# A change to a kernel

A Trainium2 kernel in Tile. Each change is traced through the code before it is run; then its result is given, and at the end why.

## The inputs

From the reference program:

~~~python
D_MODEL = 1024
BATCH = 1
SEQ = 1024
DEPTH = 1
N_M = 4
HD_M = 128
MW = N_M * HD_M
MLSTM_CHUNK = 128
CONV_W = 5
N_A = 4
HD_A = 64
AW = N_A * 2 * HD_A
D_MIX = MW + AW
Q_BLOCK = 128
REL_BUCKETS = 32
REL_MAX_DIST = 128
D_FF = 4 * D_MODEL
EPS = 1e-6
C_QK_M = 0
C_V_M = 2 * MW
C_O_M = 3 * MW
C_G = 4 * MW
C_Q_A = C_G + 4 * N_M
C_K_A = C_Q_A + AW
C_V_A = C_K_A + AW
D_IN = C_V_A + AW
kernel_name = 'hybrid_mlstm_diffattn_block'
_drawn_inputs = setup_inputs
def setup_inputs(seed: int = 0) -> dict:
    key = jax.random.key(seed)
    ks = jax.random.split(key, 20)
    f32 = jnp.float32
    nrm = lambda k, s, sc: jax.random.normal(k, s, f32) * sc
    forget_base = jnp.array([0.0, 1.0, 0.0, 1.0], f32)[:, None] * jnp.linspace(3.0, 6.0, N_M, dtype=f32)[None, :]
    return {
        'x': nrm(ks[0], (BATCH, SEQ, D_MODEL), 1.0),
        'norm1_g': 1.0 + nrm(ks[1], (DEPTH, D_MODEL), 0.02),
        'w_in': nrm(ks[2], (DEPTH, D_MODEL, D_IN), D_MODEL ** -0.5),
        'conv_w': nrm(ks[3], (DEPTH, CONV_W, 2 * MW), CONV_W ** -0.5),
        'conv_b': nrm(ks[4], (DEPTH, 2 * MW), 0.01),
        'gate_b': forget_base[None] + nrm(ks[5], (DEPTH, 4, N_M), 0.1),
        'mlstm_norm_g': 1.0 + nrm(ks[6], (DEPTH, MW), 0.02),
        'q_norm_g': 1.0 + nrm(ks[7], (DEPTH, HD_A), 0.02),
        'k_norm_g': 1.0 + nrm(ks[8], (DEPTH, HD_A), 0.02),
        'lambdas': nrm(ks[9], (DEPTH, 4, HD_A), 0.1),
        'diff_norm_g': 1.0 + nrm(ks[10], (DEPTH, AW), 0.02),
        'rel_bias': nrm(ks[11], (REL_BUCKETS, N_A), 0.5),
        'w_out': nrm(ks[12], (DEPTH, D_MIX, D_MODEL), D_MIX ** -0.5),
        'norm2_g': 1.0 + nrm(ks[13], (DEPTH, D_MODEL), 0.02),
        'w_ff1': nrm(ks[14], (DEPTH, D_MODEL, D_FF), D_MODEL ** -0.5),
        'w_ff2': nrm(ks[15], (DEPTH, D_FF, D_MODEL), D_FF ** -0.5),
    }
def setup_inputs(seed=0):
    import zlib
    import numpy as np
    out = dict(_drawn_inputs(seed))
    spreads = {}
    factors = {'conv_b': 8.0,
     'mlstm_norm_g': 7.942,
     'q_norm_g': 5.437,
     'k_norm_g': 5.831,
     'lambdas': 5.165,
     'diff_norm_g': 5.466,
     'norm2_g': 3.322}
    for name, (base, spread) in spreads.items():
        noise = np.random.default_rng([zlib.crc32(name.encode()), seed]).standard_normal(out[name].shape)
        drawn = base * np.exp(spread * noise) if base else spread * noise
        out[name] = __import__('jax').numpy.asarray(drawn.astype(out[name].dtype))
    for name, factor in factors.items():
        out[name] = (out[name] * factor).astype(out[name].dtype)
    return out
~~~

## The kernel

This version passes the check below. Parts that the changes do not touch are left out, as marked.

~~~python
import heapq
import math
from contextlib import ExitStack, nullcontext
import concourse.bass as bass
import concourse.tile as tile
from concourse import mybir
from concourse._compat import with_exitstack
from concourse.masks import make_identity
F32 = mybir.dt.float32
F32R = mybir.dt.float32r
AF = mybir.ActivationFunctionType
ALU = mybir.AluOpType
# ... lines 13 to 16 left out
KT = D // P
NC = S // P
NH = 4
HB = 512
# ... lines 21 to 40 left out
class Plan:
    def __init__(self):
        self.jobs = []
    def job(self, how, reads, writes, due=None, behind=()):
        self.jobs.append([how, reads, writes, due, behind])
    def run(self):
        jobs, n = self.jobs, len(self.jobs)
        before = [set() for _ in jobs]
        after = [set() for _ in jobs]
# ... lines 50 to 76 left out
        latest, at, t = [None] * n, {}, 4.9
# ... lines 78 to 96 left out
        while left:
            best = []
            for i in left:
                if any(k not in end for k in before[i]):
                    continue
                for e, (c, f) in jobs[i][0].items():
                    ready = max([end[k][0] + (0.0 if end[k][1] == e else lag[end[k][1]]) for k in before[i]] + [0.0])
                    best.append((max(ready, free[e]), latest[i], i, e, c, f))
# ... lines 105 to 117 left out
            out.append((start, len(out), f))
# ... lines 119 to 121 left out
def hybrid_block_kernel(ctx: ExitStack, tc: tile.TileContext, xT, xR, w_v, w_k, w_c, w_va, w_qg, w_o, w_1, w_2, w_2q, vec, rel, outT):
# ... lines 123 to 152 left out
    def add_to(dst, src):
        nc.gpsimd.dma_start(dst, src, accum_op=ALU.add, max_dma_last_dim=4096)
# ... lines 155 to 215 left out
    wraw = w2ctx.enter_context(tc.tile_pool(reuse_waits="tile", name="wraw", bufs=1))
    for i in range(2):
        wraw.tile([P, 1056], F32, tag="raw", name=f"raw_first{i}", bufs=2)
    wraw.tile([P, 56], F32, name="between")
    wpools, wsize = [], (2176, 2176, 2176, 2048, 2176)
    for name, slots, ctx2 in (("wpool2", (0, 1), w2ctx), ("wpool3", (2, 3, 4), wctx)):
        wpools.append(ctx2.enter_context(tc.tile_pool(reuse_waits="tile", name=name, bufs=1)))
# ... lines 223 to 228 left out
    def w_tiles(name, n=1024):
        i = wturn[0] % (5 if len(wpools) == 2 else 2)
        wturn[0] += 1
        raw = wraw.tile([P, 1056], F32, tag="raw", name=f"raw_{name}", bufs=2)
        return *w_both(i, name, n), raw
    def wstage(name, lo_eng, n=1024):
        hi, lo, raw = w_tiles(name, n)
        def load(src, at, n):
            sl = slice(at, at + n)
            nc.sync.dma_start(raw[:, sl], src[:, sl])
            with issued():
                nc.scalar.activation(hi[:, sl], raw[:, sl], AF.Copy)
            lo_eng.tensor_tensor(lo[:, sl], raw[:, sl], hi[:, sl].bitcast(F32), op=ALU.subtract)
# ... lines 242 to 249 left out
    kgp = kgctx.enter_context(tc.tile_pool(reuse_waits="tile", name="kgp", bufs=1, side="right"))
# ... lines 251 to 255 left out
    with tc.tile_pool(reuse_waits="tile", name="ps0", bufs=1, space=PSUM) as ps0:
# ... lines 257 to 261 left out
        sub, add, mult = ALU.subtract, ALU.add, ALU.mult
        plan = Plan()
        job = plan.job
        def half(tag, name):
# ... lines 266 to 272 left out
        x12, x21 = ([half(f"{g}{j}", f"xt{g}{j}") for j in range(4)] for g in ("xc", "xb"))
# ... lines 274 to 277 left out
        stp.tile([P, 32], F32, name="above")
        hs = gp.tile([P, 4, HB], F32, tag="z1", name="hs")
        hs = [hs[:, j] for j in range(4)]
        kt = [wraw.tile([P, 1056], F32, tag="raw", name=f"raw_k{i}", bufs=2) for i in range(2)]
# ... lines 282 to 295 left out
        def add_in(reads, writes, dst, x, kb=512, behind=()):
            job({"POOL": (kb, lambda: nc.gpsimd.dma_start(dst(), x(), accum_op=add))}, reads + writes, writes, None, behind)
# ... lines 298 to 325 left out
        def split(dst, x, at, name, g=None, both=True):
# ... lines 327 to 342 left out
        W = {}
# ... lines 344 to 353 left out
        def wsplit2(name, slots, j, x, at, first=False):
# ... lines 355 to 362 left out
        def product(to, a, an, name, slots, start, stop, first=False):
# ... lines 364 to 449 left out
        def keep(t):
            if t == 0:
                u2.append(kgp.tile([P, 4, HB], F32, tag="z1", name="u2"))
# ... lines 453 to 475 left out
        def keep3(t):
            vr[4 + t] = half(f"xb{t}", f"vr{4 + t}")
# ... lines 478 to 507 left out
        def load_x21(j):
            x21b[j] = half(f"xc{j}", f"xtx{j}")
# ... lines 510 to 524 left out
        def query_load(i):
            raw = wraw.tile([P, 1056], F32, tag="raw", name=f"raw_qa{i}", bufs=2)
            raw = raw.rearrange("p (i n) -> p i n", i=2)
            nc.sync.dma_start(raw, w_qg[i].rearrange("p (i n) -> p i n", i=2))
            wqg[i] = [None, None, raw]
        for i, slot in enumerate((0, 1, 2, 4)):
# ... lines 531 to 612 left out
    clock, table, made = [0.0], [], []
    def when(t, f, *args):
        heapq.heappush(table, (t + moved.get(len(made), 0.0), len(made), f, args))
        made.append(t)
    def tick():
        clock[0] += 1
        while table and table[0][0] < clock[0]:
            _, _, f, args = heapq.heappop(table)
            f(*args)
    def proj(src, name):
        earlier.append(copied[0])
        whi, wlo = wsplit(src, name)
        p = psA.tile([P, S], F32, tag="pj", name=f"pj_{name}")
        for half in range(2):
            sl = slice(half * HB, (half + 1) * HB)
# ... lines 628 to 633 left out
    def head_norm(pool, src, z, t, name):
# ... lines 635 to 645 left out
        ends.append(lambda: nc.vector.tensor_tensor(z8, z8, ss[:, :, None].to_broadcast([P, 8, 64]), op=ALU.mult))
# ... lines 647 to 694 left out
    def key_norm(t):
# ... lines 696 to 708 left out
        ends.append(end)
# ... lines 710 to 746 left out
        for (rows, _), at in zip(dirs, (P - 1, 0)):
# ... lines 748 to 788 left out
        for (rows, _), at in zip(dirs, (P - 1, 0)):
# ... lines 790 to 807 left out
    kgp2 = zz2ctx.enter_context(tc.tile_pool(reuse_waits="tile", name="kgp2", bufs=1, side="right"))
# ... lines 809 to 811 left out
    zs.append(kgp2.tile([P, 4, HB], F32, name="z2"))
    z1 = gp.tile([P, 4, HB], F32, tag="z1", name="z1")
    pqa = {}
    for t in range(NC):
# ... lines 816 to 837 left out
        if t == 0:
            pending.append(head_turn(kgp2, "zz", 4, zs[0], 0, False))
        if t in (2, 3, 4, 5):
            distance_bias(t - 2, out.ins)
        if t == 4:
            pending.append(head_turn(kgp2, "zz", 4, zs[1], 1, False))
            pending.append(head_turn(kgp2, "zz", 4, zs[2], 0, True))
# ... lines 845 to 872 left out
    W, PJ = {}, {4: pj0}
    need = []
    for x in fill:
        if x < 8:
            need.append((begin_at[x], x))
# ... lines 878 to 883 left out
    def w_hi(x):
        hi, _, raw = W[x]
        act(hi[:, 0:1024], raw[:, 0:1024], AF.Copy)
    def w_lo(x):
        hi, lo, raw = W[x]
        nc.gpsimd.tensor_tensor(lo[:, 0:1024], raw[:, 0:1024], hi[:, 0:1024].bitcast(F32), op=ALU.subtract)
# ... lines 890 to 899 left out
    def g_room(h):
        raw = wraw.tile([P, 1056], F32, tag="raw", name=f"raw_o{h}", bufs=2)
        hi, lo = w_both(h, f"o{h}")
        gate_w[h][0] = hi, lo, raw
        nc.sync.dma_start(raw[:, 0:1024], w_c[8 + h])
    def g_hi(h):
        hi, _, raw = gate_w[h][0]
        act(hi[:, 0:1024], raw[:, 0:1024], AF.Copy)
    def g_lo(h):
        hi, lo, raw = gate_w[h][0]
        nc.vector.tensor_tensor(lo[:, 0:1024], raw[:, 0:1024], hi[:, 0:1024].bitcast(F32), op=ALU.subtract)
# ... lines 911 to 1083 left out
    for n, t in enumerate((0.3, 0.3, 0.3, 3.9, 3.9, 6.3, 6.3, 9.4)):
        heapq.heappush(table, (t, 10**6 + n, next, (gate_steps, None)))
# ... lines 1086 to 1109 left out
        for j, k, some in turn:
# ... lines 1111 to 1125 left out
    def columns(x):
        PJ[x] = p = psA.tile([P, S], F32, tag="pj", name=f"pj_c{x}")
        for half in range(2):
            sl = slice(half * HB, (half + 1) * HB)
# ... lines 1130 to 1140 left out
    while table:
# ... lines 1142 to 1158 left out
    for tag, bufs in (("pl", 2), ("pav", 1), ("pw", 1)):
# ... lines 1160 to 1163 left out
    for half in range(2):
        for h in range(NH):
            head = Item()
            for qi in range(4):
                it = Item()
                it.h, it.half, it.qi, it.qb, it.head = h, half, qi, 4 * half + qi, head
                items.append(it)
    def att_load(it):
        h, half, hd = it.h, it.half, it.head
        hd.q = tpool.tile([P, 2, HB], F32R, tag="q", name=f"q{half}{h}", bufs=2)
        nc.gpsimd.dma_start(hd.q, q_dram[h][half])
        hd.kk = tpool.tile([P, 2, S], F32R, tag="kk", name=f"kk{half}{h}", bufs=2)
        for g in range(2):
            nc.gpsimd.dma_start(hd.kk[:, :, g * HB : (g + 1) * HB], k_dram[h][g])
        hd.toe = tpool.tile([P, NTOE], F32, tag="toe", name=f"toe{half}{h}", bufs=2)
        first = h * 2048 + 128 * (4 - 4 * half)
        nc.sync.dma_start(hd.toe, bass.AP(tensor=bt_dram.tensor, offset=bt_dram.offset + first, ap=[[1, P], [1, NTOE]]))
    def att_load_v(it):
        h, half, hd = it.h, it.half, it.head
        hd.v = tpool.tile([P, NC, P], F32, tag="v", name=f"v{half}{h}", bufs=2)
# ... lines 1184 to 1220 left out
        it.ats[j2] = at = tpool.tile([P, HB], F32, tag="at", name=f"at{it.qb}{it.h}{j2}", bufs=4)
# ... lines 1222 to 1230 left out
        it.on = tpool.tile([P, P], F32, tag="on", name=f"on{it.qb}{it.h}", bufs=6)
# ... lines 1232 to 1238 left out
    def att_turn(items, V):
        h, half = items[0].h, items[0].half
        po = psB.tile([P, HB], F32, tag="pw" if (half, h) == (0, 2) else "pav", name=f"pt{half}{h}")
# ... lines 1242 to 1244 left out
    def att_hi(it, V):
        V["mv"] = mv = mix[it.half][NH + it.h].rearrange("p i (b t) -> p i b t", t=P)
# ... lines 1247 to 1252 left out
    def load_mix(half):
        for h in range(NH):
            mix[half][h] = opool.tile([P, 2, HB], F32R, tag=f"mix{h}", name=f"mix{half}{h}")
            nc.gpsimd.dma_start(mix[half][h], mx_dram[h][half])
    r2, acc = {}, {}
    def row_norms(half):
        pc = psF.tile([P, HB], F32, tag="q2", name=f"pr2{half}")
        for t in range(4):
            nc.tensor.matmul(pc[:, t : t + 1], acc[half][:, t * P : (t + 1) * P], ones[:, 0:1], start=True, stop=True)
        rc = mpool2.tile([P, 4], F32, tag="rc", name=f"rc2{half}")
# ... lines 1263 to 1265 left out
        p = psF.tile([P, HB], F32, tag="q3", name=f"pb2{half}")
        for t in range(4):
            nc.tensor.matmul(p[:, t * P : (t + 1) * P], rc[:, t : t + 1].to_broadcast([P, P]), ident, start=True, stop=True)
        r2[half] = mpool2.tile([P, HB], F32, tag=("v", "w")[half], name=f"r2{half}")
        nc.vector.tensor_copy(r2[half], p)
# ... lines 1271 to 1281 left out
    def split_ahead(tiles, src, lo_eng, t, pre, floor=-99.0):
        T = {}
# ... lines 1284 to 1288 left out
        def lo():
            h, l, raw = T[0]
            lo_eng.tensor_tensor(l[:, 0:1024], raw[:, 0:1024], h[:, 0:1024].bitcast(F32), op=ALU.subtract)
# ... lines 1292 to 1296 left out
    def gate_pieces():
        w_at = [A["PF"] + 4 * h * A["PS"] for h in range(NH)]
        for h in range(NH):
            T = gate_w[h] if h < 2 else split_ahead(lambda h=h: w_tiles(f"o{h}"), w_c[8 + h], nc.gpsimd, w_at[h], "P")
# ... lines 1301 to 1333 left out
    def swap():
# ... lines 1335 to 1338 left out
        ypool = ctx.enter_context(tc.tile_pool(reuse_waits="tile", name="ypool", bufs=1))
# ... lines 1340 to 1342 left out
        opool = cctx.enter_context(tc.tile_pool(reuse_waits="tile", name="opool", bufs=1))
# ... lines 1344 to 1346 left out
    def w_out(n, half=0):
        raw = opool.tile([P, 1024], F32, tag="raw", name=f"raw_wo{half}{n}", bufs=2)
        hi = opool.tile([P, 1024], F32R, tag="woh", name=f"hi_wo{half}{n}", bufs=3)
        return hi, opool.tile([P, 1024], F32R, tag="wol", name=f"lo_wo{half}{n}", bufs=3), raw
    def first_half():
        sl = slice(0, HB)
        for n in range(KT):
            t = A["OF"] + 2 * n * A["OS"]
            T = split_ahead(lambda n=n: w_out(n), w_o[n], nc.gpsimd, t, "O")
# ... lines 1356 to 1402 left out
    def push(x):
        heapq.heappush(table, x)
    def at_times(slots, transfers):
        for (f, *args), t in zip(transfers, slots):
            push((t, 10**6 + 200 + len(table), f, args))
# ... lines 1408 to 1415 left out
    when(A["SW"], swap)
    first_half()
    for n, it in enumerate(items):
        item_pieces(n, it)
    def h_part(V, n, first, end):
        if first == 0:
            V[0] = psum1(n)
        k_order = (4, 5, 6, 0, 1, 2, 3, 7)
        hi, lo, _ = V["w"][0]
        for j in range(first, end):
            k = k_order[j]
            kt = slice(k * P, (k + 1) * P)
            mm3(V[0], hi[:, kt], lo[:, kt], mix[1][k][:, 0], mix[1][k][:, 1], j == 0, j == KT - 1)
    def h_room(n):
        nc.sync.dma_start(y[1][n], xT[n][:, HB:])
    def h_add(V, n):
        nc.vector.tensor_tensor(y[1][n], V[0], y[1][n], op=ALU.add)
    def h_square(V, n):
        if n == 0:
            acc[1] = opool.tile([P, HB], F32, tag="yacc1", name="yacc1")
        V["sq"] = acc[1] if n == 0 else opool.tile([P, HB], F32, tag="ysq", name=f"ysq1{n}", bufs=1)
        nc.scalar.activation(V["sq"], y[1][n], AF.Square)
        nc.scalar.dma_start(y_dram[1][n], y[1][n])
    def h_sum(V, n):
        if n > 0:
            nc.vector.tensor_tensor(acc[1], acc[1], V["sq"], op=ALU.add)
    def psum1(n):
        if n < 2:
            return psB.tile([P, HB], F32, tag=("pw", "pa")[n], name=f"pw1{n}", bufs=n + 1)
        return psF.tile([P, HB], F32, tag=f"q{4 + n % 4}", name=f"pw1{n}")
    when(A["LM"], load_mix, 1)
    u = A["HS"]
    parts_at = {0: ((0, 0, 7), (3.5, 7, 8)), 1: ((1.75, 0, 4), (2.75, 4, 7), (3.75, 7, 8))}
    ends = {0: 3.75, 1: 4.0}
    for n in range(2, KT):
        parts_at[n] = ((2 * n, 0, 4), (2 * n + 1, 4, 8))
        ends[n] = 2 * n + 2.0
    def room_at(n):
        return A["HF"] + u * ends[n - 3] + 0.01 if n > 2 else -99.0
    for n in range(KT):
        t = A["HF"] + u * parts_at[n][0][0]
        V = {"w": split_ahead(lambda n=n: w_out(n, 1), w_o[n], nc.vector, t, "H", room_at(n))}
        for p, first, end in parts_at[n]:
            when(A["HF"] + u * p, h_part, V, n, first, end)
        t = A["HF"] + u * ends[n]
        when(max(t + A["HX"], A["S2"] + 0.02), h_room, n)
        when(t + A["HE"], h_add, V, n)
        if 1 <= n < 7:
            f, *args = coarse_sums("a6")[n - 1]
            push((t + A["HE"] + 0.005, 10**6 + 200 + len(table), add_with, (n, f, *args)))
        when(t + A["HQ"], h_square, V, n)
        when(t + A["HA"], h_sum, V, n)
    def run(until):
        while table and table[0][0] < until:
            _, _, f, args = heapq.heappop(table)
            f(*args)
    run(A["S2"])
    tpool.tile([P, 88], F32, name="above")
    bctx.close()
    mctx2, fctx = ExitStack(), ExitStack()
    mpool2 = mctx2.enter_context(tc.tile_pool(reuse_waits="tile", name="mpool2", bufs=1, side="right"))
    y1pool = mctx2.enter_context(tc.tile_pool(reuse_waits="tile", name="y1pool", bufs=1, side="right"))
    xctx = ExitStack()
    xpool = xctx.enter_context(tc.tile_pool(reuse_waits="tile", name="xpool", bufs=1, side="right"))
    yq.append([y1pool.tile([P, 2, HB], F32, tag=f"y1_{j}", name=f"y1_{j}") for j in range(KT // 2)])
    y.append([yq[1][n // 2][:, n % 2] for n in range(KT)])
    def parts(pool, name, shape, tag=None, bufs=1):
        return [pool.tile(shape, F32R, tag=f"{tag or name}{x}", name=f"{name}{x}", bufs=bufs) for x in "hl"]
    def cut_hi(dst, src, idx=slice(None)):
        nc.scalar.activation(dst[0][idx], src, AF.Copy)
    def cut_lo(dst, src, idx=slice(None)):
        nc.vector.tensor_tensor(dst[1][idx], src, dst[0][idx].bitcast(F32), op=ALU.subtract)
    def cut(*args):
        cut_hi(*args)
        cut_lo(*args)
    xf = {i: parts(xpool, f"x{i}", [P, 4, HB]) for i in (1, 2)}
    wa = [parts(mpool2, f"wa{i}", [P, 2, HB]) for i in range(2)]
    wb, we = (parts(mpool2, n, [P, 2, HB]) for n in ("wb", "we"))
    wd = [parts(mpool2, f"wd{i}", [P, HB]) for i in range(2)]
    raw_e, raw_o = {}, {}
    def load_e(c, again=False):
        raw_e[c] = mpool2.tile([P, 2, HB], F32, tag="re", name=f"re{c}{'b' if again else ''}", bufs=2)
        nc.sync.dma_start(raw_e[c].rearrange("p a b -> p (a b)"), w_1[2 * c])
    def load_o(c):
        if c % 2 == 0:
            raw_o[c] = mpool2.tile([P, 2, HB], F32, tag="ro", name=f"ro{c}")
        else:
            raw_o[c] = ypool.tile([P, 2, HB], F32, tag="y0_0", name=f"ro{c}")
        nc.sync.dma_start(raw_o[c].rearrange("p a b -> p (a b)"), w_1[2 * c + 1])
    def w_a(c):
        return (*wa, wb, we)[c] if c < 4 else wa[c % 2]
    def normed(l, j):
        for n in (2 * j, 2 * j + 1):
            nc.vector.scalar_tensor_tensor(y[l][n], y[l][n], g2[:, n : n + 1], r2[l], op0=ALU.mult, op1=ALU.mult)
    def block(k, l):
        return [yq[l][2 * k], yq[l][2 * k + 1]]
    def x_part(i, src, j):
        return xf[i], src[j], (slice(None), slice(2 * j, 2 * j + 2))
    psctx.close()
    psF = ctx.enter_context(tc.tile_pool(reuse_waits="tile", name="psF", bufs=1, space=PSUM))
    norms = row_norms(0)
    when(A["N0"], next, norms)
    when(A["N1"], next, norms, None)
    for j in range(4):
        t = A["XN"] + j * A["XD"]
        when(t, normed, 0, j)
        when(t + A["XH"], lambda a: cut_hi(*a), x_part(1 + j // 2, block(j // 2, 0), j % 2))
        when(t + A["XL"], lambda a: cut_lo(*a), x_part(1 + j // 2, block(j // 2, 0), j % 2))
        t = A["WN"] + j * A["WD"]
        when(A["RE"] if j < 2 else t - 2 * A["WD"] + A["WL"] + 0.01, load_e, j)
        when(t, lambda c: cut_hi(w_a(c), raw_e[c]), j)
        when(t + A["WL"], lambda c: cut_lo(w_a(c), raw_e[c]), j)
    run(1e9)
    order.close()
    cctx.close()
    x2pool = fctx.enter_context(tc.tile_pool(reuse_waits="tile", name="x2pool", bufs=1))
    xf |= {i: parts(x2pool, f"x{i}", [P, 4, HB]) for i in (3, 6, 5, 7, 4)}
    order = ctx.enter_context(ExitStack())
    order.enter_context(tc.manual_schedule())
    moved = {
        15: 0.182, 117: 0.641, 118: 0.463, 119: -0.067, 125: 0.086, 127: 2.061, 131: 1.462, 137: -0.345, 139: -0.54,
        147: -0.499, 159: -0.024, 403: 0.444, 404: 0.722, 405: 0.71, 406: 0.304, 417: -0.257, 418: -0.02,
        446: -0.049, 478: 0.543, 581: 0.182, 600: 0.109, 654: 0.417, 655: 0.138, 656: 0.274, 663: 0.859, 668: 0.021,
        670: -0.17, 677: 0.348, 682: 1.979,
    }
    table = []
    def when(t, f, *args):
        table.append((t + moved.get(len(table), 0.0), len(table), f, args))
    bank = {}
    def product(p, wf, wi, i, start, stop):
        for k in range(4):
            kt = slice(k * P, (k + 1) * P)
            wh, wl = (x[wi][:, kt] for x in wf)
            xh, xl = (x[:, k] for x in xf[i])
            go = start and k == 0
            nc.tensor.matmul(p, wh, xh, start=go, stop=False, skip_group_check=True)
            nc.tensor.matmul(p, wh, xl, start=False, stop=False, skip_group_check=True)
            nc.tensor.matmul(p, wl, xh, start=False, stop=stop and k == 3, skip_group_check=True)
    def psum(c, x):
        q = 4 * (c % 2) + x
        if x == 0 and c < N_FIRST:
            q = (0, 1, 4, 5, 6, 7)[c]
        bank[c, x] = psF.tile([P, HB], F32, tag=f"q{q}", name=f"m{c}_{x}")
        return bank[c, x]
    at = lambda i: (slice(None), i)
    ops = {
        1: lambda c: product(psum(c, 0), w_a(c), at(0), 1, True, True),
        2: lambda c: product(bank[c, 0], w_a(c), at(1), 2, False, True),
        6: lambda c: product(psum(c, 1), wb, at(0), 6, True, True),
        5: lambda c: product(psum(c, 2), we, at(1), 5, True, True),
        7: lambda c: product(psum(c, 3), we, at(0), 7, True, True),
        3: lambda c: product(bank[c, 2], wb, at(1), 3, False, True),
        4: lambda c: product(bank[c, 3], wd[c % 2], at(slice(None)), 4, False, True),
    }
    ends_at, begin = {}, {}
    for c in range(N_FIRST):
        when(max(2 * c - 1, 0), ops[1], c)
        ends_at[1, c] = max(2 * c, 1)
        t = min(2 * c + 2, 2 * N_FIRST - 1)
        when(t, ops[2], c)
        ends_at[2, c] = t + 1
    t = 2 * N_FIRST
    for c in range(N_PAIR):
        begin[c] = t
        last = (1, 6, 2, 5, 7, 3, 4)
        for i in (6, 5, 7, 3, 4) if c < N_FIRST else last if c == N_PAIR - 1 else (1, 6, 5, 7, 2, 3, 4):
            when(t, ops[i], c)
            t += 1
            ends_at[i, c] = t
    begin[N_PAIR] = T2 = t
    t1, tv, tw, sq1, sq2, gs1, gs2 = {}, {}, {}, {}, {}, {}, {}
    sub, add = ALU.subtract, ALU.add
    def mlp_tile(tag, c, bufs=1):
        return mpool2.tile([P, HB], F32, tag=tag, name=f"{tag}_{c}", bufs=bufs)
    def store(i, c, src, eng=nc.sync):
        eng.dma_start(g_dram[i - 1][c // 2][c % 2], src)
    def relu2(t, src=None, to=None):
        nc.scalar.activation(t, t if src is None else src, AF.Relu)
        nc.scalar.activation(t, t, AF.Square)
        if to is not None:
            store(*to, t, nc.scalar)
    def keep1(c):
        t1[c] = mlp_tile("x1", c, 2)
        nc.scalar.activation(t1[c], bank[c, 0], AF.Copy)
    def first_sq1(c):
        sq1[c] = mlp_tile("w" if c in (3, 5) else "v", f"s{c}")[:, None]
        relu2(sq1[c][:, 0], bank[c, 0], (1, c))
    def new_sq1(c):
        sq1[c] = y1pool.tile([P, 2, HB], F32, tag="y1_0", name=f"sq1_{c}")
    def s11(c):
        new_sq1(c)
        relu2(sq1[c][:, 0], bank[c, 0], (1, c))
    def again_x1(c):
        t1[c] = mlp_tile("x1", f"b{c}", 2)
        nc.sync.dma_start(t1[c], x_dram[c])
    def again_s11(c):
        new_sq1(c)
        nc.sync.dma_start(sq1[c][:, 0], g_dram[0][c // 2][c % 2])
    def make_v(c):
        tv[c] = mlp_tile("v", c)
        nc.vector.tensor_tensor(tv[c], bank[c, 1], t1[c], op=sub)
    def make_w(c):
        tw[c] = mlp_tile("w", c)
        nc.vector.tensor_tensor(tw[c], tv[c], bank[c, 2], op=sub)
    def c22(c):
        pool, tag = (ypool, "y0_1") if c in (1, 3, 5) else (y1pool, "y1_1")
        sq2[c] = pool.tile([P, 2, HB], F32, tag=tag, name=f"sq2_{c}")
        nc.vector.tensor_tensor(sq2[c][:, 1], tw[c], bank[c, 3], op=sub)
    def c12(c):
        nc.vector.tensor_tensor(sq1[c][:, 1], bank[c, 2], tv[c], op=sub)
    def c21(c):
        nc.vector.tensor_tensor(sq2[c][:, 0], tv[c], bank[c, 3], op=sub)
    def sums1(c):
        gs1[c] = y1pool.tile([P, 2, HB], F32, tag="y1_2", name=f"gs1_{c}")
        nc.vector.tensor_tensor(gs1[c][:, 0], sq2[c][:, 1], sq1[c][:, 1], op=sub)
        nc.vector.tensor_tensor(gs1[c][:, 1], sq1[c][:, 0], sq1[c][:, 1], op=sub)
    def sums2(c):
        gs2[c] = y1pool.tile([P, 2, HB], F32, tag="y1_3", name=f"gs2_{c}")
        nc.vector.tensor_tensor(gs2[c][:, 0], sq2[c][:, 1], gs1[c][:, 1], op=add)
    def sums3(c):
        nc.vector.tensor_tensor(gs2[c][:, 1], gs2[c][:, 0], sq2[c][:, 0], op=sub)
    for c in range(N_PAIR):
        e = {i: ends_at[i, c] + 0.01 for i in ops}
        when(e[1], keep1, c)
        if c < N_FIRST:
            when(e[1] + 0.6, lambda c: nc.sync.dma_start(x_dram[c], t1[c]), c)
            when(e[2], first_sq1, c)
            when(begin[c] - (0.6 if c > 0 else 2), again_x1, c)
            when(begin[c] + 1.2, again_s11, c)
        else:
            when(e[2], s11, c)
        when(e[6], make_v, c)
        when(e[5], make_w, c)
        when(e[7], c22, c)
        when(e[7] + 0.3, lambda c: relu2(sq2[c][:, 1], to=(3, c)), c)
        d = c == N_PAIR - 1
        late = 1.35 if d else 0
        when(e[3] + late, c12, c)
        when(e[3] + 0.3 + late, lambda c: relu2(sq1[c][:, 1]), c)
        when(e[4] + late, c21, c)
        when(e[4] + 0.3 + late, lambda c: relu2(sq2[c][:, 0], to=(2, c)), c)
        when(e[4] + (7.5 if d else 0.28), sums1, c)
        when(e[4] + (10.5 if d else 0.8), sums2, c)
        when(e[4] + (14 if d else 1.3 if c + 1 < N_FIRST else 1.4), sums3, c)
        for d, i, f in ((0.9, 7, lambda c: gs1[c][:, 0]), (0.95, 5, lambda c: gs1[c][:, 1]),
# ... lines 1661 to 1672 stand in the diff
        "d": lambda c: (wd[c % 2], raw_o[c][:, 1]),
        "u": lambda c: (wb, raw_e[c][:, 0], at(0)),
        "3": lambda c: (wb, raw_e[c][:, 1], at(1)),
        "e": lambda c: (we, raw_o[c]),
    }
    def when_cut(hi, lo, x, c):
        when(hi, lambda: cut_hi(*parts_of[x](c)))
        when(lo, lambda: cut_lo(*parts_of[x](c)))
    def when_sum(t, f, c):
        when(t, f, c)
    for n in range(1, N_PAIR):
        b = begin[n - 1]
        if n == 1:
            when_cut(b + 2.2, b + 2.5, "d", n)
            when(b + 2.5, sum_s, n)
            when(b + 2.6, sum_7, n)
            when(b + 3.1, sum_u, n)
            when_cut(b + 3.45, b + 4.3, "u", n)
            when(b + 4.4, sum_3, n)
            when_cut(b + 3.8, b + 5.35, "e", n)
            when_cut(b + 5.4, b + 5.9, "3", n)
        elif n <= N_FIRST:
            when_cut(b + 0.9, b + 1.55, "d", n)
            when(b + 1.6, sum_s, n)
            when(b + 2.3, sum_7, n)
            when(b + 2.31, sum_u, n)
            when_cut(b + 2.55, b + 2.8, "u", n)
            when(b + 3.3, sum_3, n)
            when_cut(b + 2.9, b + 3.55, "e", n)
            when_cut(b + 4.02, b + 4.25, "3", n)
        else:
            when_cut(b + 2.5, b + 3.3, "d", n)
            when(b + 3.35, sum_s, n)
            when(b + 4.3, sum_7, n)
            when(b + 4.35, sum_u, n)
            when(b + 4.4, sum_3, n)
            when_cut(b + 5.3, b + 5.6, "e", n)
            when_cut(b + 5.8, b + 6.2, "u", n)
            when_cut(b + 7.5, b + 8.1, "3", n)
        if n >= N_FIRST:
            when_cut(b + 1.5, b + 2.1, "a", n)
        if n + 2 < N_PAIR:
            when(begin[n] + (0.95 if n == 1 else -0.4 if n <= N_FIRST else 1.2), load_e, n + 2, n + 2 < N_FIRST)
            when(begin[n] + (0.95 if n == 1 else -0.8), load_o, n + 2)
# ... lines 1717 to 1722 stand in the diff
    for j, t in enumerate((2.4, 3.6, 4.1, 4.6)):
        when(t, normed, 1, j)
    when(0.1, load_e, 4)
    when(0.2, load_o, 0)
    when_cut(3.0, 3.2, "a", 4)
    when(3.1, load_e, 5)
    when_cut(5.0, 5.15, "a", 5)
    when(5.0, load_e, 0, True)
    when(7.0, load_e, 1, True)
    def when_x(hi, lo, i, src, j):
        when(hi, lambda: cut_hi(*x_part(i, src, j)))
        when(lo, lambda: cut_lo(*x_part(i, src, j)))
    for j in range(2):
        d = 0.45 * j
        when(5.6 + d, diff, b11, b11, b12, sub, j)
        when_x(5.1 + d, 6.5 + d, 3, b22, j)
        when(7.4 + d, diff, b12, b22, b12, sub, j)
        when(8.3 + d, diff, b22, b22, b11, add, j)
        when_x(8.9 + d, 9.2 + d, 6, b22, j)
        when_x(6.9 + d, 10.95 + d, 5, b11, j)
        when_x(9.9 + d, 12.9 + d, 7, b12, j)
        when(14.02 + 2 * d, diff, b21, b22, b21, sub, j)
        when_x(14.3 + 2 * d, 14.5 + 2 * d, 4, b21, j)
    when_cut(8.2, 10.05, "d", 0)
    when(10.1, sum_s, 0)
# ... lines 1748 to 1754 stand in the diff
    when(12.5, load_o, 2)
    when(13.2, load_e, 2, True)
    NJ = N_PAIR // 2
    P_ORDER = (1, 2, 7, 5, 6, 4, 3)
    U2 = 1.035
    steps = []
    coarse = [(one, 0, j) for one in (6, 7, 5) for j in range(NJ)]
    for two in (1, 2, 3, 4):
        if two == 1:
            steps += [coarse.pop(0)]
        for n, p in enumerate(P_ORDER):
            steps += [(two, p, q) for q in range(2)]
            if (two, n) not in ((2, 6), (3, 6), (4, 1), (4, 3), (4, 6)) and coarse:
                steps += [coarse.pop(0)]
    step_at, t = [], T2
    for i, p, _ in steps:
        step_at.append(t)
        t += U2 if p else 2
    step_at.append(t)
    nth, rank = {}, []
    for i, p, _ in steps:
        rank.append(nth.setdefault(p > 0, 0))
        nth[p > 0] += 1
    place = {x: s for s, x in enumerate(steps)}
    end_of = {i: step_at[max(s for s, x in enumerate(steps) if x[0] == i) + 1] for i in range(1, 8)}
    zpools = {}
    wide, zbx = {}, {}
    def open_za():
        xctx.close()
        zpools["a"] = mctx2.enter_context(tc.tile_pool(reuse_waits="tile", name="zapool", bufs=1, side="right"))
        wide[1] = [zpools["a"].tile([P, 4, 2, HB], F32, tag=f"A{q}", name=f"wide1{q}") for q in range(2)]
    def open_z():
        fctx.close()
        zpools["z"] = ctx.enter_context(tc.tile_pool(reuse_waits="tile", name="zpool", bufs=1))
        zp["w"].append(parts(zpools["z"], "zw", [P, 2, HB]))
        zp["g"].append(parts(zpools["z"], "zg", [P, 2, HB]))
    def add_row(x):
        table.append(x)
    copier[0] = nc.sync
    def pairs(first, each, what):
        for n, (copy, more) in enumerate(zip(*what)):
            for x, d in ((copy, -2.6), (more, 0)):
                table.append((first + each * n + d, 10**6 + len(table), x[0], x[1:]))
    pairs(44.2, 3.4, [coarse_sums(f"{x}6")[6:] + coarse_sums(f"{x}3") + coarse_sums(f"{x}5") for x in "ca"])
    when(ends_at[2, N_PAIR - 1], open_za)
    when(T2, open_z)
    zp = {"w": list(wa), "g": [we, wb]}
    def zparts(x, s):
        return zp[x][s % 3]
    def z_tile(name, tag, bufs=1, pool="z"):
        return zpools[pool].tile([P, 2, HB], F32, tag=tag, name=name, bufs=bufs)
    def four(x):
        return x.rearrange("p a b -> p (a b)").rearrange("p (j n) -> p j n", n=256)
    def open_wide(i):
        pool, tag = ("z", "B") if i in (2, 4) else ("a", "A")
        wide[i] = [zpools[pool].tile([P, 4, 2, HB], F32, tag=f"{tag}{q}", name=f"wide{i}{q}") for q in range(2)]
    def load_wide(i, j):
        nc.sync.dma_start(wide[i][j // 4][:, j % 4], g_dram[i - 1][j].rearrange("c p t -> p c t"))
    def load_half(i, j, th):
        sl = slice(th * 256, (th + 1) * 256)
        nc.sync.dma_start(wide[i][j // 4][:, j % 4, :, sl], g_dram[i - 1][j][:, :, sl].rearrange("c p t -> p c t"))
    def quarter(i, q, b, th):
        return wide[i][q][:, :, b, th * 256 : (th + 1) * 256]
    operand = {1: (0, 0), 2: (1, 0), 5: (0, 0), 6: (0, 0), 7: (0, 1), 3: (1, 1), 4: (0, 0)}
    def wide_sum(i, p, q):
        b11, b12, b21, b22 = (quarter(i, q, *x) for x in ((0, 0), (0, 1), (1, 0), (1, 1)))
        out, x, y, op = {5: (b11, b11, b12, sub), 6: (b11, b22, b11, add), 7: (b12, b22, b12, sub), 4: (b11, b11, b21, sub)}[p]
        nc.vector.tensor_tensor(out, x, y, op=op)
    zraw, graw = {}, {}
    held = {}
    def load_w(s):
        i, p, x = steps[s]
        if p == 1 and i in (1, 3) or s == 0:
            t = mpool2.tile([P, 2, HB], F32, tag="re" if s == 0 or x == 0 else "ro", name=f"zw{s}", bufs=2 if s == 0 or x == 0 else 1)
        elif p == 1:
            t = z_tile(f"zw{s}", "rc", 2)
        else:
            t = z_tile(f"zw{s}", "zt", 4)
        if p == 1:
            held[i, x] = t
# ... lines 1835 to 1839 left out
    def more_w(s):
# ... lines 1841 to 1843 left out
        nc.gpsimd.dma_start(four(zraw[s]), w2_fine(i, *{7: (1, 0), 6: (1, 1), 3: (0, 1), 5: (1, 0)}[p], q), accum_op=add)
# ... lines 1845 to 1897 left out
    def add_rest(d, row, half, k):
        for n in range(2):
            nc.gpsimd.dma_start(d[k][:, n], y_dram[half][4 * row + 2 * k + n], accum_op=add)
# ... lines 1901 to 1904 left out
    def out_pair(d, row, half, k):
        for n in range(2):
            nc.sync.dma_start(outT[4 * row + 2 * k + n][:, half * HB : (half + 1) * HB], d[k][:, n])
# ... lines 1908 to 2033 left out
    for _, _, f, args in sorted(table, key=lambda x: x[:2]):
        f(*args)
    mpool2.tile([P, 80], F32, name="above2")
    mctx2.close()
def _buckets():
# ... lines 2039 to 2042 left out
    for i in range(2047):
# ... lines 2044 to 2046 left out
        else:
            runs.append([b, i, i + 1])
    return runs
def kernel(x, norm1_g, w_in, conv_w, conv_b, gate_b, mlstm_norm_g, q_norm_g, k_norm_g, lambdas,
# ... lines 2051 to 2083 left out
    ins = {
# ... lines 2085 to 2092 left out
        "w_1": ctile(np.asarray(w_ff1)[0]),
# ... lines 2094 to 2100 left out
    for name, a in ins.items():
        arrays[f"in_{name}_dram"] = a
        args.append(nc.dram_tensor(f"in_{name}_dram", a.shape, mybir.dt.from_np(a.dtype), kind="ExternalInput").ap())
# ... lines 2104 to 2109 left out
~~~

## The check

Each version is built for the chip and then run in the instruction-level simulator with its race detector on. The run must end, and the outputs must be finite and agree with the reference within bounds. A version can fail by a data race, a semaphore race, a deadlock, NaN or inf, wrong values, a read of memory that it has not written, or a refusal by the build. The simulator fills memory that was never written with NaN and refuses most reads of bytes that still belong to an earlier tile. Tile gives a tile its slot at its first write; tiles of one tag take their slots in the order in which the code first writes them, while other ready work may be reordered; a deadlock over slots is found when the kernel is built.

## Change 1, to the kernel above

~~~diff
--- before.py
+++ after.py
@@ -1661,12 +1661,20 @@
                         (1.3, 6, lambda c: gs2[c][:, 0]), (1.9, 4, lambda c: gs2[c][:, 1])):
             when(e[4] + d + (10 if c == N_PAIR - 1 and i == 6 else 14 if c == N_PAIR - 1 else 0), lambda c, i, f: store(i, c, f(c)), c, i, f)
     def sum_s(c):
+        if c < 2:
+            return
         nc.vector.tensor_tensor(raw_o[c][:, 1], raw_o[c][:, 0], raw_o[c][:, 1], op=add)
     def sum_7(c):
+        if c < 2:
+            return
         nc.vector.tensor_tensor(raw_o[c][:, 0], raw_o[c][:, 0], raw_e[c][:, 0], op=add)
     def sum_u(c):
+        if c < 2:
+            return
         nc.vector.tensor_tensor(raw_e[c][:, 0], raw_e[c][:, 0], raw_o[c][:, 1], op=add)
     def sum_3(c):
+        if c < 2:
+            return
         nc.vector.tensor_tensor(raw_e[c][:, 1], raw_e[c][:, 1], raw_e[c][:, 0], op=add)
     parts_of = {
         "a": lambda c: (w_a(c), raw_e[c]),
@@ -1717,6 +1725,18 @@
     b11, b21, b12, b22 = block(0, 0), block(1, 0), block(0, 1), block(1, 1)
     def diff(out, a, b, op, j):
         nc.vector.tensor_tensor(out[j], a[j], b[j], op=op)
+    def add_block(raw, c, half, n):
+        nc.gpsimd.dma_start(raw[c][:, half], w_1[2 * c + n // 2][:, n % 2 * HB : (n % 2 + 1) * HB], accum_op=add)
+    def by_transfer(t, raw, c, *adds):
+        for half, n in adds:
+            table.append((t, 10**6 + len(table), add_block, (raw, c, half, n)))
+    chain = (0, 2), (1, 0), (0, 3), (1, 2), (1, 3)
+    by_transfer(2.5, raw_o, 0, (0, 0))
+    by_transfer(5.05, raw_e, 0, *chain)
+    by_transfer(7.05, raw_e, 1, *chain)
+    by_transfer(10.07, raw_o, 0, (1, 2))
+    by_transfer(12.25, raw_o, 1, (0, 0))
+    by_transfer(begin[0] + 2.55, raw_o, 1, (1, 2))
     norms = row_norms(1)
     when(0.95, next, norms)
     when(1.95, next, norms, None)
@@ -1748,7 +1768,7 @@
     when(10.2, sum_7, 0)
     when(10.3, sum_u, 0)
     when_cut(10.5, 10.9, "u", 0)
-    when_cut(10.95, 11.8, "e", 0)
+    when_cut(12.0, 12.6, "e", 0)
     when(12.3, sum_3, 0)
     when_cut(12.4, 12.7, "3", 0)
     when(12.2, load_o, 1)
~~~

### Trace

1. Hunks in order.
 - `sum_s`, `sum_7`, `sum_u` and `sum_3` return at once for c < 2, so VectorE no longer writes `raw_o[0/1]` or `raw_e[0/1]`.
 - New `add_block` and `by_transfer` append accumulating gpsimd DMAs from `w_1` straight to `table`. They touch tags "re", "ro" and "y0_0", and DRAM `w_1`.
 - The "e" cut of c = 0 moves from 10.95/11.8 to 12.0/12.6.
 - No PSUM bank, pool or shape changes.

2. Algebra. Call the loaded halves E0, E1 (`w_1[2c]`) and O0, O1 (`w_1[2c+1]`). The old sums give o1 = O0+O1, o0 = O0+E0, e0 = E0+O0+O1 and e1 = E1+E0+O0+O1. In `add_block`, n = 0, 1, 2, 3 names E0, E1, O0, O1. `chain` adds O0 and O1 to half 0, and E0, O0, O1 to half 1. `raw_o` gets (0,0) = E0 and (1,2) = O0. The final contents equal the old ones, provided each add follows its load.

3. Operand legality. The destination is [P, HB] F32 in SBUF, and the source is [P, 512] F32 in DRAM. It is issued from gpsimd with accumulate, which the Trainium skill's DMA page allows only on that queue. Repeated accumulates on the same bytes need semaphore waits, and Tile's dependency tracking supplies those for tiles it follows. Nothing is refused on this ground.

4. Is c = 1 cut before its adds? Nominal times for n = 1 with b = begin[0] = 12: the "d" cut is at 14.2 and 14.5, and `moved` shifts the second. The add of O0 to o1 is at 14.55. Whether "d" lo precedes that add depends on `moved`, so the index arithmetic has to be done.

5. How `moved` is keyed: `table.append((t + moved.get(len(table), 0.0), len(table), f, args))`. The key is the length of `table`. `by_transfer` also appends to `table`, 1+5+5+1+1+1 = 14 entries, and the diff leaves `moved` alone. Which entries receive the corrections now?

6. The definitions of `N_FIRST` and `N_PAIR` are left out, but printed code fixes them. `(0, 1, 4, 5, 6, 7)[c]` for c < N_FIRST, together with explicit "a" cuts of 4 and 5 and `if n >= N_FIRST` for the rest, gives 6. `wide` has two tiles of 4 pairs and `NJ = N_PAIR // 2`, so N_PAIR = 16.

7. Count from `table = []`.
 - First product loop: 6*2 = 12 entries.
 - Second: 6*5 + 10*7 = 100, total 112.
 - Per-c epilogue: c < 6 makes 1+4+4+7+4 = 20 and other c make 17, so 120+170 = 290, total 402.
 - Loop over n: n = 1 takes 402..415. Key 403 is then the lo cut of "d", and 404, 405, 406 are `sum_s`, `sum_7`, `sum_u`, a sensible run of corrections that supports the count.
 - n = 2..5 take 14 each to 471, n = 6 takes 16 to 487, n = 7..13 take 16 each to 599, and n = 14, 15 take 14 each to 627.
 - `by_transfer` therefore starts at 628 and fills 628..641.

8. This settles step 4. Key 403 precedes the insertion, so "d" lo of c = 1 is at 14.5+0.444 = 14.944. The add `by_transfer(begin[0] + 2.55, raw_o, 1, (1, 2))` is at 14.55 and is traced first. "d" hi at 14.2 has read O1, while lo subtracts it from O0+O1. Together hi + lo still approximates O0+O1, not O1. That is a wrong weight for product 4 of c = 1, a finite fault.

9. After the insertion, the old positions were: norms 628, 629; `normed` 630..633; `load_e` 4 at 634; `load_o` 0 at 635; "a" 4 at 636, 637; `load_e` 5 at 638; "a" 5 at 639, 640; `load_e(0, True)` 641; `load_e(1, True)` 642. Each is now 14 higher, so the two reloads sit at 655 and 656. `moved` holds 655: 0.138 and 656: 0.274. The reload of 0 is at 5.138 and its chain at 5.05. The reload of 1 is at 7.274 and its chain at 7.05. Both chains are emitted before the reload they were meant to follow.

10. What is `raw_e[0]` when the chain at 5.05 runs? It is still the tile "re0" of the first `load_e(0)`, made in `run(1e9)`. Tag "re" has bufs=2. Write order is re0, re1, re2, re3 in the earlier section, then re4 (0.1) and re5 (3.1). The slot of re0 or that of re1 had to pass to re2. The new writes are accesses of re0 after its successors of tag "re".

11. How does Tile treat that? A release depends on all accessors of the tile. re2's first write, the sync DMA in `load_e(2)`, needs the slot of re0 or re1, hence the release of one of them, hence the five gpsimd adds into it. These sections run under `tc.manual_schedule()`, so within each section queue order is as written. On gpsimd, the adds at 5.05 stand behind the add at 2.5 into `raw_o[0]`. That one needs `load_o(0)` at 0.2, issued on sync. `load_o(0)` stands on sync behind `load_e(4)` at 0.1, and that, by the order of the tag, behind `load_e(2)`. The cycle is: `load_e(2)` → release of re0 or re1 → its chain → add to `raw_o[0]` → `load_o(0)` → `load_e(2)`.

12. Other shifted keys, briefly. 682: 1.979 now lands on old 668, `diff` b21 for j = 1, moving it to 14.92+1.979 = 16.899. The x4 cuts of j = 1 at 15.2 and 15.4 then read b21 before the difference, another wrong value. 663 delays the x6 lo of j = 0 to 10.059, still before product 6 at 12. 670 puts the x4 lo of j = 0 at 14.33, after its hi at 14.3, so that one holds.

13. The moved "e" cut at 12.0/12.6 follows the adds at 2.5 and 10.07 and precedes product 5 at 13. "d" 0 is now at 8.2 and 10.05 without a correction, before the add at 10.07. Both are in order.

14. Weighing. The slot cycle of step 11 is met while the kernel is built, before any value exists. The wrong values of steps 8, 9 and 12 would show if the build got through. The forecast is a failure, first as a deadlock over the "re" slots.

Verdict before the run: it deadlocks (chance of passing: 4 in 100).

### Result

The version deadlocked.

~~~text
DeadlockException: Deadlock detected!
Tile re2_6130 (needed by I-6131, InstDMACopy from kernel.py::1498) is waiting for a slot of tag 're' of pool 'mpool2' (bufs=2); all of that tag's slots are held by re0_5976, re1_5978.
If the tiles on a line above must be live at the same time, raise bufs= for their tag or give some of them another tag.
  line 2125, in kernel: with tile.TileContext(nc) as tc:
~~~

## Trying a fix

Steps 5, 9 and 11 found this: shifted `moved` keys put both chains before their reloads. The message's `re2_6130`, needed by I-6131, waits for a slot, and both are held, by `re0_5976` and `re1_5978`. Keys must survive; step 8's early add must also move.

~~~diff
--- before.py
+++ after.py
@@ -1731,11 +1731,4 @@
         for half, n in adds:
             table.append((t, 10**6 + len(table), add_block, (raw, c, half, n)))
-    chain = (0, 2), (1, 0), (0, 3), (1, 2), (1, 3)
-    by_transfer(2.5, raw_o, 0, (0, 0))
-    by_transfer(5.05, raw_e, 0, *chain)
-    by_transfer(7.05, raw_e, 1, *chain)
-    by_transfer(10.07, raw_o, 0, (1, 2))
-    by_transfer(12.25, raw_o, 1, (0, 0))
-    by_transfer(begin[0] + 2.55, raw_o, 1, (1, 2))
     norms = row_norms(1)
     when(0.95, next, norms)
@@ -1775,4 +1768,11 @@
     when(12.5, load_o, 2)
     when(13.2, load_e, 2, True)
+    chain = (0, 2), (1, 0), (0, 3), (1, 2), (1, 3)
+    by_transfer(2.5, raw_o, 0, (0, 0))
+    by_transfer(5.05, raw_e, 0, *chain)
+    by_transfer(7.05, raw_e, 1, *chain)
+    by_transfer(10.07, raw_o, 0, (1, 2))
+    by_transfer(12.25, raw_o, 1, (0, 0))
+    by_transfer(begin[0] + 2.95, raw_o, 1, (1, 2))
     NJ = N_PAIR // 2
     P_ORDER = (1, 2, 7, 5, 6, 4, 3)
~~~

The 14 entries now follow key 682, the last in `moved`, so the reloads return to 5.0 and 7.0, ahead of their chains at 5.05 and 7.05. The last add, at 14.95, follows the "d" lo cut at 14.944 and precedes the "e" cut at 15.8. `load_o(2)` at 12.5 waits for the "e" lo at 12.6, without a visible cycle. Left-out gpsimd work is the remaining risk, and a pass is likely. Chance of passing: 85 in 100.

The patched version passed the check.

The run confirms that the build now orders the instructions and that values agree; it was not run on a chip. The patch cures the fault and keeps every transfer of the change. Only the last add gives way, from 14.55 to 14.95, just 0.006 past the "d" lo cut. No run tested that move alone, so the wrong value at 14.55 follows from the code and was not shown by a run. The printed code shows no further place to mend.

## Why change 1 failed

A correction looked up by the table's length belongs to a position, not to an entry. Any append ahead of a corrected entry therefore hands that entry's correction to another. The rule comes from `table.append((t + moved.get(len(table), 0.0), len(table), f, args))`. Before the change, only the 628 entries of the recount stood ahead of `when(0.95, next, norms)`, so each correction met its own entry and each reload rebound `raw_e[c]` before the later uses.

On a chip. The build stops while the instructions are being ordered, so no program exists and nothing reaches a chip.

The trace in hindsight. Steps 5, 7 and 9 decided it, and step 11 carried them to the `re` slots. The recount agrees: 12, 112, 402, 628, then 14 inserted entries. Step 11's "These sections run under `tc.manual_schedule()`" is printed only for the second section. For the first it rests on left-out lines, and the message does not print the cycle.

The second faults recount correctly, but no run showed either alone: the add to `raw_o[1]` ahead of its lo cut, and the b21 `diff` at 16.899 after cuts at 15.2 and 15.4. The patched version has neither. Its add stands at 14.95, and key 682 again meets its own entry, the lo cut of "3" for c = 0.

To carry over. When entries are inserted into a table whose time corrections are looked up by `len(table)`, recount the keys of every later entry and re-sort by the corrected times. Check especially that an access through a rebound name such as `raw_e[c]` still follows the call that rebinds it.
